# A change to a kernel

A Trainium2 kernel in Tile. Each change is traced through the code before it is run; then its result is given, and at the end why.

## The inputs

From the reference program:

~~~python
D_MODEL = 1024
BATCH = 1
SEQ = 2048
DEPTH = 1
DEC_BATCH = 8
DEC_SEQ = 4
PAST_LEN = 16384
PAGE_SIZE = 128
N_META = 16
D_MIX = D_MODEL
LRU_WIDTH = D_MIX // 2
LRU_HEADS = 8
LRU_HEAD_DIM = LRU_WIDTH // LRU_HEADS
LRU_C = 8.0
CONV_K = 4
SSD_INNER = D_MIX - LRU_WIDTH
SSD_HEAD_DIM = 64
SSD_HEADS = SSD_INNER // SSD_HEAD_DIM
SSD_GROUPS = 2
SSD_STATE = 128
SSD_CONV_DIM = SSD_INNER + 2 * SSD_GROUPS * SSD_STATE
SSD_CHUNK = 128
D_FF = 3 * D_MODEL
FFN_CONV_K = 3
P_IN = 2 * LRU_WIDTH + SSD_INNER + SSD_CONV_DIM + SSD_HEADS
EPS = 1e-6
kernel_name = "hymba_rglru_ssd_convffn_step"
_first_inputs = setup_inputs
_narrow_inputs = setup_inputs
~~~

The reference program's inputs, by name, type and shape:

~~~text
x_prompt: float32 [1, 2048, 1024]
x_sample: float32 [8, 4, 1024]
state_lru_conv: float32 [1, 8, 3, 512]
state_lru_h: float32 [1, 8, 512]
state_ssd_conv: float32 [1, 8, 3, 1024]
state_ssd: float32 [1, 8, 8, 64, 128]
state_ffn_conv: float32 [1, 8, 2, 6144]
meta_tokens: float32 [16, 1024]
norm_mix: float32 [1, 1024]
w_in: float32 [1, 1024, 2568]
lru_conv_w: float32 [1, 4, 512]
lru_conv_b: float32 [1, 512]
lru_wa: float32 [1, 8, 64, 64]
lru_ba: float32 [1, 512]
lru_wx: float32 [1, 8, 64, 64]
lru_bx: float32 [1, 512]
lru_a_param: float32 [1, 512]
lru_out_norm: float32 [1, 512]
ssd_conv_w: float32 [1, 4, 1024]
ssd_conv_b: float32 [1, 1024]
ssd_dt_bias: float32 [1, 8]
ssd_a_log: float32 [1, 8]
ssd_d: float32 [1, 8]
ssd_out_norm: float32 [1, 512]
w_out: float32 [1, 1024, 1024]
norm_ffn: float32 [1, 1024]
ffn_w_up: float32 [1, 1024, 6144]
ffn_conv_w: float32 [1, 3, 6144]
ffn_conv_b: float32 [1, 6144]
ffn_w_down: float32 [1, 3072, 1024]
norm_final: float32 [1024]
~~~

## The kernel

This version passes the check below.

~~~python
import contextlib
import math
import concourse.bass as bass
import concourse.tile as tile
from concourse import mybir
F32 = mybir.dt.float32
F32R = mybir.dt.float32r
BF16 = mybir.dt.bfloat16
AF = mybir.ActivationFunctionType
ALU = mybir.AluOpType
MUL, ADD, SUB, MAX = ALU.mult, ALU.add, ALU.subtract, ALU.max
PSUM = bass.MemoryType.PSUM
DRAM = bass.MemoryType.DRAM
P = 128
D = 1024
NS, NSS, NM = 8, 4, 16
SROWS = NS * NSS
MISC = SROWS + NM
NT = 16
EPS = 1e-6
GC1 = 0.044715
GC0 = math.sqrt(2.0 / math.pi)
PLAN_A = [["m", 0, 1], [2, 3, 4], [5, 6, 7], [8, 9, 10], [11, 12, 13], [14, 15]]
PLAN_B = [["m", 0, 1, 2, 3], [4, 5, 6, 7], [8, 9, 10, 11], [12, 13, 14, 15]]
NMAX = 384
SMALL = [("lcw", (4, 4)), ("lcb", (4,)), ("scw", (8, 4)), ("scb", (8,)), ("ba", (4,)), ("bx", (4,)), ("apar", (4,)), ("lon", (4,)), ("son", (4,)), ("dvec", (4,)), ("dtb", (8,)), ("alog", (8,)), ("st_lh", (4, 8)), ("st_lc", (4, 8, 3)), ("st_sc", (8, 8, 3)), ("w_dt", (8, 8)), ("U", (128,)), ("M1", (128,)), ("ones", (128,)), ("wa", (4, 128)), ("wx", (4, 128))]
SMALL_W = sum(math.prod(z) for _, z in SMALL)
NFMAX = 546
AHEAD = 2
START = len(PLAN_A[0])
START2 = 3 * START
GT_BUFS = 2
class Bag:
    pass
def build(tc, i, o):
    nc = tc.nc
    V, A, G, PE = nc.vector, nc.scalar, nc.gpsimd, nc.tensor
    ld = nc.sync.dma_start
    prog = []
    with contextlib.ExitStack() as es:
        es.enter_context(tc.manual_schedule(engines={mybir.EngineType.PE}))
        cp = es.enter_context(tc.tile_pool(name="const", bufs=1))
        wp = es.enter_context(tc.tile_pool(name="w", bufs=3))
        pp = es.enter_context(tc.tile_pool(name="ps", bufs=2, space=PSUM))
        hp = es.enter_context(tc.tile_pool(name="h", bufs=1))
        dp = es.enter_context(tc.tile_pool(name="scr", bufs=1, space=DRAM))
        phase = es.enter_context(contextlib.ExitStack())
        ident = cp.tile([P, P], F32, name="ident", tag="ident")
        gain = cp.tile([P, D], F32, name="gain", tag="gain")
        neghalf = cp.tile([P, 1], F32, name="neghalf", tag="neghalf")
        x2d = [dp.tile([P, D], F32, name=f"x2_{t}", tag=f"x2_{t}") for t in range(NT)]
        x2m = dp.tile([SROWS + 2, D], F32, name="x2_m", tag="x2_m")
        def psum(tag):
            return pp.tile([P, 512], F32, name=tag, tag=tag)
        def load_w(src):
            raw = wp.tile([P, 1024], F32, name="wraw", tag="wraw", bufs=2)
            ld(raw, src)
            return raw
        def split_w(raw):
            hi = wp.tile([P, 1024], F32R, name="whi", tag="whi")
            lo = wp.tile([P, 1024], F32R, name="wlo", tag="wlo")
            A.activation(hi, raw, AF.Copy)
            V.tensor_tensor(lo, raw, hi.bitcast(F32), op=SUB)
            return hi, lo, raw
        def mm3(ps, pairs):
            n = len(pairs)
            for k, ((lh, ll), (rh, rl)) in enumerate(pairs):
                PE.matmul(ps, lh, rh, start=(k == 0), stop=False)
                PE.matmul(ps, lh, rl, start=False, stop=False)
                PE.matmul(ps, ll, rh, start=False, stop=(k == n - 1))
        def group_mm(ps, w, h, n0, n1):
            mm3(ps[:, :n1 - n0], [((w[0][:, c * P:(c + 1) * P], w[1][:, c * P:(c + 1) * P]),
                                   (h[0][:, c, n0:n1], h[1][:, c, n0:n1])) for c in range(8)])
        def tile_mm(ps, w2, yh, yl, ks, off, T):
            prs = []
            for j, k in enumerate(ks):
                wh, wl, _ = w2[j // 2]
                ws = slice((j % 2) * 512, (j % 2) * 512 + 512)
                prs.append(((yh[:, k, off:off + T], yl[:, k, off:off + T]), (wh[:, ws], wl[:, ws])))
            mm3(ps[:T, :], prs)
        def rstd_tile():
            return hp.tile([P, 1], F32, name="rstd", tag="rstd", bufs=8)
        def sum_squares(x, rows, width):
            ss = hp.tile([P, 1], F32, name="nss", tag="nss", bufs=8)
            junk = hp.tile([P, D], BF16, name="junk", tag="junk", bufs=1)
            A.activation(junk[:rows, :width], x, AF.Square, accum_out=ss[:rows])
            return ss
        def rstd_of(ss, rows, width):
            r = rstd_tile()
            G.tensor_scalar(r[:rows], ss[:rows], 1.0 / width, EPS, op0=MUL, op1=ADD)
            G.tensor_tensor(r[:rows], r[:rows], neghalf[:rows], op=ALU.pow)
            return r
        class Normed:
            def __init__(self, tiles):
                self.tiles = tiles
                self.h = None
                self.x = {}
            def alloc(self):
                if self.h is None:
                    self.h = [hp.tile([P, 8, NFMAX], F32R, name=nm, tag=nm) for nm in ("hhi", "hlo")]
            def norm(self, q, also=None):
                src, off, rows = self.tiles[q]
                x = hp.tile([P, D], F32, name="x", tag="x", bufs=3)
                v = src()
                if v[1]:
                    ld(x[:rows], v[0])
                    if also:
                        also()
                    y = x
                else:
                    y = v[0]
                r = rstd_of(sum_squares(y[:rows], rows, D), rows, D)
                V.scalar_tensor_tensor(x[:rows], y[:rows], r[:rows], gain[:rows], op0=MUL, op1=MUL)
                self.x[q] = x
            def turn(self, q, half):
                self.alloc()
                x = self.x[q]
                _, off, rows = self.tiles[q]
                hhi, hlo = self.h
                c0 = 4 * half
                ps = psum("tr")
                for c in range(4):
                    PE.transpose(ps[:, c * rows:(c + 1) * rows], x[:rows, (c0 + c) * P:(c0 + c + 1) * P],
                                 ident[:rows, :rows])
                pv = ps[:, 0:4 * rows].rearrange("p (c t) -> p c t", c=4)
                hv = hhi[:, c0:c0 + 4, off:off + rows]
                A.activation(hv, pv, AF.Copy)
                V.tensor_tensor(hlo[:, c0:c0 + 4, off:off + rows], pv, hv.bitcast(F32), op=SUB)
        def add(fn, *srcs):
            prog.append((fn, srcs))
        def weave(main, side):
            for k, (fn, srcs) in enumerate(main):
                add(fn, *srcs)
                for task in side.get(k, ()):
                    add(task)
            assert all(k < len(main) for k in side)
        k = Bag()
        for nm, v in list(locals().items()):
            if nm != "k":
                setattr(k, nm, v)
        h_b = Normed(b_tiles(k, 0, None))
        phase_a(k, h_b)
        phase_b(k, h_b)
        flat = [s for fn, srcs in prog for s in srcs]
        raws, split, used = [], [], 0
        for n, (fn, srcs) in enumerate(prog):
            if n < START:
                fn()
                continue
            ahead = AHEAD if n >= START2 else 0
            while len(raws) < min(len(flat), used + len(srcs) + AHEAD):
                raws.append(load_w(flat[len(raws)]))
            while len(split) < min(len(flat), used + len(srcs) + ahead):
                split.append(split_w(raws[len(split)]))
            ws = split[used:used + len(srcs)]
            used += len(srcs)
            fn(*ws)
def b_tiles(k, si, acc):
    tiles, off = [], 0
    for q, t in enumerate(PLAN_B[si]):
        rows = SROWS + 2 if t == "m" else P
        if acc is None:
            tiles.append((lambda t=t: (k.x2m if t == "m" else k.x2d[t], True), off, rows))
        else:
            tiles.append((lambda q=q: (acc[q][1], False), off, rows))
        off += rows
    return tiles
def softplus_small(k, pool, x, n):
    V, A = k.V, k.A
    def t(nm):
        return pool.tile([P, n], F32, name=nm, tag="sp_" + nm + str(n), bufs=1)
    ax, e, s, s2, p = t("ax"), t("e"), t("s"), t("s2"), t("p")
    V.scalar_tensor_tensor(ax, x, -1.0, x, op0=MUL, op1=MAX)
    A.activation(e, ax, AF.Exp, scale=-1.0)
    V.tensor_scalar(s, e, 2.0, None, op0=ADD)
    V.reciprocal(s, s)
    V.tensor_tensor(s, s, e, op=MUL)
    V.tensor_tensor(s2, s, s, op=MUL)
    V.tensor_scalar(p, s2, 1.0 / 17, None, op0=MUL)
    for d in (15, 13, 11, 9, 7, 5, 3):
        V.scalar_tensor_tensor(p, p, 1.0 / d, s2, op0=ADD, op1=MUL)
    V.scalar_tensor_tensor(p, p, 1.0, s, op0=ADD, op1=MUL)
    V.tensor_scalar(ax, x, 0.0, None, op0=MAX)
    V.scalar_tensor_tensor(x, p, 2.0, ax, op0=MUL, op1=ADD)
G0 = 7 * NS
W0 = G0 + 3
def g7(z):
    return z[:, 0:G0].rearrange("p (b k) -> p b k", k=7)
def s4(z):
    return z.rearrange("p (b k) -> p b k", k=NSS)
def v8(z):
    return z.rearrange("p (h d) -> p h d", h=8)
def phase_a(k, h_b):
    V, A, G, PE, ld, i, o, psum, ident = k.V, k.A, k.G, k.PE, k.ld, k.i, k.o, k.psum, k.ident
    add, gain = k.add, k.gain
    c = {}
    E = Bag()
    def x_src(t):
        return i["x_misc"] if t == "m" else i["x_p"][t * P:(t + 1) * P, :]
    def columns(si):
        cols, off = [], 0
        for t in PLAN_A[si]:
            rows = MISC if t == "m" else P
            cols.append((t, off, rows))
            off += rows
        return cols, off
    norms = [k.Normed([(lambda t=t: (x_src(t), True), off, rows) for t, off, rows in columns(si)[0]])
             for si in range(len(PLAN_A))] + [h_b]
    def begin():
        ld(ident, i["ident"])
        ld(gain, i["gmix"])
    def setup():
        ca = k.phase.enter_context(k.tc.tile_pool(name="ca", bufs=1))
        sp = k.phase.enter_context(k.tc.tile_pool(name="sa", bufs=2))
        E.ca, E.sp = ca, sp
        packed = ca.tile([P, SMALL_W], F32, name="packed", tag="packed")
        ld(packed, i["small"])
        pos = 0
        for nm, shp in SMALL:
            w = math.prod(shp)
            v = packed[:, pos:pos + w]
            if len(shp) == 2:
                v = v.rearrange("p (a b) -> p a b", a=shp[0])
            elif len(shp) == 3:
                v = v.rearrange("p (a b c) -> p a b c", a=shp[0], b=shp[1])
            c[nm] = v
            pos += w
        for nm, shp in (("Um", [MISC, MISC]), ("M1m", [MISC, MISC]), ("bmask", [MISC, 9]), ("sel", [40, 8])):
            c[nm] = ca.tile(shp, F32, name=nm, tag=nm)
            ld(c[nm], i[nm])
        for nm, shp, dt in (("wdt", [P, 8, 40], F32R), ("k2", [P, 4], F32), ("nk2", [P, 4], F32), ("hc", [P, 4], F32),
                            ("o_lc", [P, 4, 9, 3], F32), ("o_lh", [P, 4, 9], F32), ("o_sc", [P, 8, 9, 3], F32),
                            ("halo", [P, 12, 3], F32)):
            c[nm] = ca.tile(shp, dt, name=nm, tag=nm)
        wdt, wraw = c["wdt"], c["w_dt"]
        zt = sp.tile([P, 8, 40], F32, name="zt", tag="R")
        G.memset(zt, 0.0)
        V.tensor_copy(wdt, zt)
        V.tensor_copy(wdt[:, :, 0:8], wraw)
        V.tensor_tensor(wdt[:, :, 32:40], wraw, wdt[:, :, 0:8].bitcast(F32), op=SUB)
        A.activation(c["alog"], c["alog"], AF.Exp)
        V.tensor_scalar(c["alog"], c["alog"], -1.0, None, op0=MUL)
        for nm, f in (("scw", 0.5), ("scb", 0.5), ("ba", 0.5), ("bx", 0.5), ("apar", -1.0)):
            V.tensor_scalar(c[nm], c[nm], f, None, op0=MUL)
        softplus_small(k, sp, c["apar"], 4)
        V.tensor_scalar(c["k2"], c["apar"], -4.0, None, op0=MUL)
        V.tensor_scalar(c["nk2"], c["apar"], 4.0, None, op0=MUL)
    G.memset(k.neghalf, -0.5)
    for q in range(len(norms[0].tiles)):
        add(lambda q=q: norms[0].norm(q, begin if q == 0 else None))
    for q in range(len(norms[0].tiles)):
        add(lambda q=q: norms[0].turn(q, 0))
        add(lambda q=q: norms[0].turn(q, 1))
    add(setup)
    for si in range(len(PLAN_A)):
        phase_a_tile(k, E, c, si, columns(si), norms[si], norms[si + 1], x_src)
    def end():
        for nm in ("o_lc", "o_lh", "o_sc"):
            ld(o[nm], c[nm])
        ld(o["o_sp"], E.S)
    add(end)
def phase_a_tile(k, E, c, si, columns, norm, norm2, x_src):
    V, A, G, PE, ld, i, o, psum, ident = k.V, k.A, k.G, k.PE, k.ld, k.i, k.o, k.psum, k.ident
    first, last = si == 0, si == len(PLAN_A) - 1
    cols, N = columns
    nt = len(cols)
    W = (W0 + N - SROWS) if first else N + 3
    NC = W - 3
    main, side = [], {}
    T_ = Bag()
    def at(slot, fn, *args):
        side.setdefault(slot, []).append(lambda: fn(*args))
    def tmp(nm, width=NMAX + 3, bufs=2, rows=P, tag=None):
        return E.sp.tile([rows, width], F32, name=nm, tag=tag or nm, bufs=bufs)
    def project(w):
        ps = psum("mm")
        k.group_mm(ps, w, norm.h, 0, N)
        return ps
    def conv(g, ps, w, b, st, st_out):
        buf = tmp("xr", bufs=3)
        if first:
            b8 = g7(buf)
            G.tensor_copy(b8[:, :, 0:3], st)
            G.memset(buf[:, G0:W0], 0.0)
            A.activation(b8[:, :, 3:7], s4(ps[:, 0:SROWS]), AF.Copy)
            A.activation(buf[:, W0:W], ps[:, SROWS:N], AF.Copy)
            G.tensor_copy(st_out[:, 0:NS, :], b8[:, :, 4:7])
        else:
            G.tensor_copy(buf[:, 0:3], c["halo"][:, g, :])
            A.activation(buf[:, 3:W], ps[:, :N], AF.Copy)
        G.tensor_copy(st_out[:, NS, :] if last else c["halo"][:, g, :], buf[:, W - 3:W])
        cv = tmp("cv", bufs=3)
        A.activation(cv[:, 3:W], buf[:, 3:W], AF.Identity, scale=w[:, 3:4], bias=b)
        for t in (2, 1, 0):
            V.scalar_tensor_tensor(cv[:, 3:W], buf[:, t:t + NC], w[:, t:t + 1], cv[:, 3:W], op0=MUL, op1=ADD)
        return cv
    def dt_main():
        hhi, hlo = norm.h
        ps = psum("mm")
        for z in range(8):
            PE.matmul(ps[:40, :N], c["wdt"][:, z, :], hhi[:, z, :N], start=(z == 0), stop=False)
            PE.matmul(ps[:40, :N], c["wdt"][:, z, :], hlo[:, z, :N], start=False, stop=(z == 7))
        T_.dtT = tmp("dtT", NMAX, rows=40, tag="gq")
        A.activation(T_.dtT[:, :N], ps[:40, :N], AF.Copy)
    def dt_turn():
        dt = T_.dt = E.sp.tile([P, 3, 8], F32, name="dt", tag="dt")
        if first:
            G.memset(dt, 0.0)
        ps = psum("yy")
        for q, (t, off, T) in enumerate(cols):
            PE.matmul(ps[:T, q * 8:(q + 1) * 8], T_.dtT[:, off:off + T], c["sel"], start=True, stop=True)
        for q, (t, off, T) in enumerate(cols):
            V.tensor_tensor(dt[:T, q, :], ps[:T, q * 8:(q + 1) * 8], c["dtb"][:T], op=ADD)
        softplus_small(k, E.sp, dt.rearrange("p a b -> p (a b)")[:, :nt * 8], nt * 8)
        T_.dtA = E.sp.tile([P, 3, 8], F32, name="dtA", tag="dtA")
        V.tensor_tensor(T_.dtA[:, :nt, :], dt[:, :nt, :], c["alog"][:, None, :].to_broadcast([P, nt, 8]), op=MUL)
    def masks(q):
        return (c["Um"], c["M1m"]) if cols[q][0] == "m" else (c["U"], c["M1"])
    def decays():
        z0 = 1 if first else 0
        n = (nt - z0) * 8
        dA = T_.dtA[:, z0:nt, :].rearrange("p a b -> p (a b)")
        ps = psum("yy")
        for z, m in enumerate((c["U"], c["M1"], c["ones"])):
            PE.matmul(ps[:, z * n:(z + 1) * n], m, dA, start=True, stop=True)
        ex = tmp("ex", 72)
        A.activation(ex[:, 0:3 * n], ps[:, 0:3 * n], AF.Exp)
        T_.ex = {}
        for q in range(z0, nt):
            T_.ex[q] = [ex[:, z * n + (q - z0) * 8:z * n + (q - z0) * 8 + 8] for z in range(3)]
        if first:
            T = MISC
            dm = E.sp.tile([T, 9, 8], F32, name="dtm", tag="dtm", bufs=1)
            V.tensor_tensor(dm, T_.dtA[:T, 0, None, :].to_broadcast([T, 9, 8]),
                            c["bmask"][:, :, None].to_broadcast([T, 9, 8]), op=MUL)
            ps = psum("yy")
            PE.matmul(ps[:T, 0:8], c["Um"], T_.dtA[:T, 0, :], start=True, stop=True)
            PE.matmul(ps[:T, 8:16], c["M1m"], T_.dtA[:T, 0, :], start=True, stop=True)
            PE.matmul(ps[:, 16:88], c["ones"][:T, :], dm.rearrange("p a b -> p (a b)"), start=True, stop=True)
            ex = tmp("exm", 88, bufs=1)
            A.activation(ex[:T, 0:16], ps[:T, 0:16], AF.Exp)
            A.activation(ex[:, 16:88], ps[:, 16:88], AF.Exp)
            T_.ex[0] = [ex[:T, 0:8], ex[:T, 8:16], ex[:, 16:88]]
    T_.L = {}
    def make_R(q):
        T = cols[q][2]
        R = T_.L[q] = tmp("R", 8 * P)
        G.tensor_tensor(R[:T, 0:8 * T].rearrange("p (h t) -> p h t", h=8),
                        masks(q)[0][:, None, :].to_broadcast([T, 8, T]),
                        T_.dtA[:T, q, :, None].to_broadcast([T, 8, T]), op=MUL)
    def seg(q):
        T = cols[q][2]
        R = T_.L[q]
        for g in range(2):
            gs = slice(g * 4 * T, (g + 1) * 4 * T)
            ps = psum("sg")
            PE.matmul(ps[:T, 0:4 * T], masks(q)[1], R[:T, gs], start=True, stop=True)
            A.activation(R[:T, gs], ps[:T, 0:4 * T], AF.Exp)
    T_.xbc = []
    def xbc_main(j):
        def fn(w):
            cv = conv(4 + j, project(w), c["scw"][:, j, :], c["scb"][:, j:j + 1], c["st_sc"][:, j], c["o_sc"][:, j])
            th = tmp("th", bufs=3)
            A.activation(th[:, 3:W], cv[:, 3:W], AF.Tanh)
            xo = tmp(f"xbc{j}", NMAX, bufs=1)
            if first:
                V.scalar_tensor_tensor(s4(xo[:, 0:SROWS]), g7(th)[:, :, 3:7], 1.0, g7(cv)[:, :, 3:7], op0=ADD, op1=MUL)
                V.scalar_tensor_tensor(xo[:, SROWS:N], th[:, W0:W], 1.0, cv[:, W0:W], op0=ADD, op1=MUL)
            else:
                V.scalar_tensor_tensor(xo[:, :N], th[:, 3:W], 1.0, cv[:, 3:W], op0=ADD, op1=MUL)
            T_.xbc.append(xo)
        return fn
    T_.q = [Bag() for _ in cols]
    def chunk2(q):
        t, off, T = cols[q]
        Q, xbc, dt = T_.q[q], T_.xbc, T_.dt
        cs_ = slice(off, off + T)
        L3 = T_.L[q][:T, 0:8 * T].rearrange("p (h t) -> p h t", h=8)
        Q.ecs, Q.ede, Q.etot = T_.ex[q]
        psx = psum("tr")
        for j in range(4):
            PE.transpose(psx[:T, j * P:(j + 1) * P], xbc[j][:, cs_], ident)
        psg = psum("tr")
        for g in range(2):
            PE.matmul(psg[:T, g * T:(g + 1) * T], xbc[4 + g][:, cs_], xbc[6 + g][:, cs_], start=True, stop=True)
        for g in range(2):
            PE.transpose(psg[:T, 256 + g * P:256 + (g + 1) * P], xbc[4 + g][:, cs_], ident)
        Gm = E.sp.tile([P, 2, P], F32, name="Gm", tag="Gm", bufs=1)
        V.tensor_tensor(Gm[:T, :, :T], psg[:T, 0:2 * T].rearrange("p (g t) -> p g t", g=2),
                        masks(q)[0][:, None, :].to_broadcast([T, 2, T]), op=MUL)
        Q.xdt, Q.xdd, Q.bt = tmp("xdt", 512, bufs=1), tmp("xdd", 512, bufs=1), tmp("bt", 256, bufs=1)
        V.tensor_tensor(v8(Q.xdt[:T]), v8(psx[:T, :]), dt[:T, q, :, None].to_broadcast([T, 8, 64]), op=MUL)
        A.activation(Q.bt[:T], psg[:T, 256:512], AF.Copy)
        for g in range(2):
            V.tensor_tensor(L3[:, 4 * g:4 * g + 4, :], L3[:, 4 * g:4 * g + 4, :],
                            Gm[:T, g, None, :T].to_broadcast([T, 4, T]), op=MUL)
        G.tensor_tensor(v8(Q.xdd[:T]), v8(Q.xdt[:T]), Q.ede[:, :, None].to_broadcast([T, 8, 64]), op=MUL)
        Q.L3 = L3
    def gsl(g):
        return slice(256 * g, 256 * g + 256)
    def misc_blocks(b0, b1):
        t, off, T = cols[0]
        Q, xbc = T_.q[0], T_.xbc
        if b0 == 0:
            Q.psi, Q.psi2 = psum("yy"), psum("sg")
            Q.cm = []
            for g in range(2):
                cm = tmp("cm", NMAX, bufs=GT_BUFS, tag="gt").rearrange("p (b t) -> p b t", b=NS)
                Q.cm.append(cm)
                G.memset(cm, 0.0)
                for b in range(NS):
                    A.activation(cm[:, b, 4 * b:4 * b + 4], xbc[6 + g][:, off + 4 * b:off + 4 * b + 4], AF.Copy)
        for b in range(b0, b1):
            bm = tmp("bm", NMAX, rows=MISC, tag="gq")[:, 0:256]
            V.tensor_scalar(bm, Q.bt[:T], c["bmask"][:, b:b + 1], None, op0=MUL)
            psn = psum("tr")
            for g in range(2):
                PE.matmul(psn[:, gsl(g)], bm[:, g * P:(g + 1) * P], Q.xdd[:T, gsl(g)], start=True, stop=True)
            if b == NS:
                E.S = tmp("S", 512)
                V.tensor_copy(E.S, psn)
                continue
            s = tmp("sst", 512, bufs=3, tag="xo")
            ld(s, i["st_ss"][b])
            for g in range(2):
                PE.matmul((Q.psi2 if g else Q.psi)[:T, 0:256], Q.cm[g][:, b, :], s[:, gsl(g)],
                          start=(b == 0), stop=(b == NS - 1))
            tot = Q.etot[:, 8 * b:8 * b + 8]
            G.tensor_tensor(v8(s[:, :]), v8(s[:, :]), tot[:, :, None].to_broadcast([P, 8, 64]), op=MUL)
            V.tensor_tensor(s, s, psn, op=ADD)
            ld(o["o_ss"][b], s)
    def chunk3(q):
        t, off, T = cols[q]
        Q, xbc = T_.q[q], T_.xbc
        psy = psum("yy")
        for h in range(8):
            PE.matmul(psy[:T, h * 64:(h + 1) * 64], Q.L3[:, h, :], Q.xdt[:T, h * 64:(h + 1) * 64], start=True, stop=True)
        yt = Q.yt = tmp("yt", 512, bufs=1)
        if t == "m":
            for g, z in enumerate((Q.psi, Q.psi2)):
                V.tensor_tensor(yt[:T, gsl(g)].rearrange("p (h d) -> p h d", h=4), z[:T, 0:256].rearrange("p (h d) -> p h d", h=4),
                                Q.ecs[:, 4 * g:4 * g + 4, None].to_broadcast([T, 4, 64]), op=MUL)
        else:
            psi = psum("yy")
            for g in range(2):
                PE.matmul(psi[:T, gsl(g)], xbc[6 + g][:, off:off + T], E.S[:, gsl(g)], start=True, stop=True)
            V.tensor_tensor(v8(yt[:T]), v8(psi[:T, :]), Q.ecs[:, :, None].to_broadcast([T, 8, 64]), op=MUL)
        V.tensor_tensor(yt[:T], yt[:T], psy[:T, :], op=ADD)
        if t != "m":
            Q.S2 = tmp("S", 512)
            G.tensor_tensor(v8(Q.S2[:, :]), v8(E.S[:, :]), Q.etot[:, :, None].to_broadcast([P, 8, 64]), op=MUL)
    def chunk4(q):
        t, off, T = cols[q]
        Q, xbc = T_.q[q], T_.xbc
        if q == 0:
            T_.ys = E.sp.tile([P, 4, NMAX], F32, name="ys", tag="ys", bufs=1)
        if t != "m":
            psn = psum("yy")
            for g in range(2):
                PE.matmul(psn[:, gsl(g)], Q.bt[:T, g * P:(g + 1) * P], Q.xdd[:T, gsl(g)], start=True, stop=True)
            V.tensor_tensor(Q.S2, Q.S2, psn, op=ADD)
            E.S = Q.S2
        pst = psum("tr")
        for j in range(4):
            PE.transpose(pst[:, j * T:(j + 1) * T], Q.yt[:T, j * P:(j + 1) * P], ident[:T, :T])
        for j in range(4):
            V.scalar_tensor_tensor(T_.ys[:, j, off:off + T], xbc[j][:, off:off + T], c["dvec"][:, j:j + 1],
                                   pst[:, j * T:(j + 1) * T], op0=MUL, op1=ADD)
    T_.xc, T_.h = {}, []
    def lru_main(j):
        def fn(w):
            T_.xc[j] = conv(j, project(w), c["lcw"][:, j, :], c["lcb"][:, j:j + 1], c["st_lc"][:, j], c["o_lc"][:, j])
        return fn
    def lru_gates(j):
        if j == 0:
            T_.a4 = E.sp.tile([P, 4, NMAX + 3], F32, name="a4", tag="a4", bufs=1)
            T_.m4 = E.sp.tile([P, 4, NMAX + 3], F32, name="m4", tag="m4", bufs=1)
        a4, m4, xc, k2, nk2 = T_.a4, T_.m4, T_.xc[j], c["k2"][:, j:j + 1], c["nk2"][:, j:j + 1]
        xi = tmp(f"xi{j}", bufs=1)
        th, thi = tmp("th", bufs=3), tmp("th", bufs=3)
        psa, psx = psum("sg"), psum("sg")
        PE.matmul(psa[:, :NC], c["wa"][:, j, :], xc[:, 3:W], start=True, stop=True)
        PE.matmul(psx[:, :NC], c["wx"][:, j, :], xc[:, 3:W], start=True, stop=True)
        A.activation(th[:, 3:W], psa[:, :NC], AF.Tanh, scale=0.5, bias=c["ba"][:, j:j + 1])
        A.activation(thi[:, 3:W], psx[:, :NC], AF.Tanh, scale=0.5, bias=c["bx"][:, j:j + 1])
        A.activation(a4[:, j, 3:W], th[:, 3:W], AF.Exp, scale=k2, bias=k2)
        A.activation(th[:, 3:W], th[:, 3:W], AF.Tanh, scale=nk2, bias=nk2)
        V.scalar_tensor_tensor(xi[:, 3:W], thi[:, 3:W], 1.0, xc[:, 3:W], op0=ADD, op1=MUL)
        G.tensor_tensor(thi[:, 3:W], a4[:, j, 3:W], a4[:, j, 3:W], op=MUL)
        V.scalar_tensor_tensor(m4[:, j, 3:W], thi[:, 3:W], 1.0, th[:, 3:W], op0=ADD, op1=MUL)
        T_.h.append(xi)
    def lru_scan():
        a4, m4, hc = T_.a4, T_.m4, c["hc"]
        A.activation(m4[:, :, 3:W], m4[:, :, 3:W], AF.Sqrt)
        for j in range(4):
            h = T_.h[j]
            V.scalar_tensor_tensor(m4[:, j, 3:W], h[:, 3:W], 0.5, m4[:, j, 3:W], op0=MUL, op1=MUL)
            if first:
                G.memset(g7(a4[:, j])[:, :, 2:3], 0.0)
                G.tensor_copy(g7(m4[:, j])[:, :, 2:3], c["st_lh"][:, j, :, None])
                for z in (a4, m4):
                    G.memset(z[:, j, W0 - 1:W0], 0.0)
                V.tensor_tensor_scan(h[:, 2:W], a4[:, j, 2:W], m4[:, j, 2:W], 0.0, op0=MUL, op1=ADD)
                G.tensor_copy(c["o_lh"][:, j, 0:NS, None], g7(h)[:, :, 6:7])
            else:
                V.tensor_tensor_scan(h[:, 3:W], a4[:, j, 3:W], m4[:, j, 3:W], hc[:, j:j + 1], op0=MUL, op1=ADD)
            G.tensor_copy(hc[:, j:j + 1], h[:, W - 1:W])
            if last:
                G.tensor_copy(c["o_lh"][:, j, NS:NS + 1], h[:, W - 1:W])
    def finish(part, j, y, gv):
        if part == 0 and j == 0:
            T_.y = [E.sp.tile([P, 8, NMAX], F32R, name=nm, tag=nm, bufs=1) for nm in ("yhi", "ylo")]
            T_.sacc = [tmp(f"sacc{z}", NMAX, bufs=1) for z in range(2)]
        yhi, ylo = T_.y
        sacc = T_.sacc[part]
        z = 4 * part + j
        A.activation(yhi[:, z, :N], y, AF.Identity, scale=gv[:, j:j + 1])
        V.scalar_tensor_tensor(ylo[:, z, :N], y, gv[:, j:j + 1], yhi[:, z, :N].bitcast(F32), op0=MUL, op1=SUB)
        if j == 0:
            A.activation(sacc[:, :N], y, AF.Square)
        else:
            sq = tmp("gq", NMAX)
            A.activation(sq[:, :N], y, AF.Square)
            G.tensor_tensor(sacc[:, :N], sacc[:, :N], sq[:, :N], op=ADD)
    def gate_main(j):
        def fn(w):
            ps = project(w)
            gt, sq = tmp("gt", NMAX, bufs=GT_BUFS), tmp("gq", NMAX)
            T_.gt = getattr(T_, "gt", {})
            T_.gt[j] = gt
            A.activation(gt[:, :N], ps[:, :N], AF.Copy)
            A.activation(sq[:, :N], ps[:, :N], AF.Square)
            V.scalar_tensor_tensor(sq[:, :N], sq[:, :N], 1.0 / GC1, gt[:, :N], op0=ADD, op1=MUL)
            A.activation(sq[:, :N], sq[:, :N], AF.Tanh, scale=GC0 * GC1)
            V.scalar_tensor_tensor(gt[:, :N], sq[:, :N], 1.0, gt[:, :N], op0=ADD, op1=MUL)
        return fn
    def lru_out(j):
        gt, h = T_.gt[j], T_.h[j]
        if first:
            V.scalar_tensor_tensor(s4(gt[:, 0:SROWS]), s4(gt[:, 0:SROWS]), 0.5, g7(h)[:, :, 3:7], op0=MUL, op1=MUL)
            V.scalar_tensor_tensor(gt[:, SROWS:N], gt[:, SROWS:N], 0.5, h[:, W0:W], op0=MUL, op1=MUL)
        else:
            V.scalar_tensor_tensor(gt[:, :N], gt[:, :N], 0.5, h[:, 3:W], op0=MUL, op1=MUL)
        finish(0, j, gt[:, :N], c["lon"])
    def z_main(j):
        def fn(w):
            ps = project(w)
            gt, sq = tmp("gt", NMAX, bufs=GT_BUFS), tmp("gq", NMAX)
            T_.gt[j] = gt
            A.activation(gt[:, :N], ps[:, :N], AF.Copy)
            A.activation(sq[:, :N], ps[:, :N], AF.Tanh, scale=0.5)
            V.scalar_tensor_tensor(gt[:, :N], sq[:, :N], 1.0, gt[:, :N], op0=ADD, op1=MUL)
        return fn
    def ssd_out(j):
        y = T_.ys[:, j, :N]
        V.scalar_tensor_tensor(y, T_.gt[j][:, :N], 0.5, y, op0=MUL, op1=MUL)
        finish(1, j, y, c["son"])
    T_.rs = {}
    def out_rstd(part):
        ps = psum("yy")
        for q, (t, off, T) in enumerate(cols):
            PE.matmul(ps[:T, q:q + 1], T_.sacc[part][:, off:off + T], c["ones"][:, 0:1], start=True, stop=True)
        for q, (t, off, T) in enumerate(cols):
            r = T_.rs[part, q] = k.hp.tile([P, 1], F32, name="ors", tag="ors", bufs=8)
            V.tensor_scalar(r[:T], ps[:T, q:q + 1], 1.0 / 512, EPS, op0=MUL, op1=ADD)
            G.tensor_tensor(r[:T], r[:T], k.neghalf[:T], op=ALU.pow)
    T_.xo = {}
    def out_main(half, part, q):
        hcol = slice(half * 512, half * 512 + 512)
        def fn(*w):
            t, off, T = cols[q]
            if w:
                T_.w2 = w
            if part == 0:
                x = T_.xo[q] = tmp("xo", 512, bufs=3)
                ld(x[:T], x_src(t)[:, hcol])
            ps = psum("mm")
            k.tile_mm(ps, T_.w2, T_.y[0], T_.y[1], range(4 * part, 4 * part + 4), off, T)
            x = T_.xo[q]
            V.scalar_tensor_tensor(x[:T], ps[:T, :], T_.rs[part, q][:T], x[:T], op0=MUL, op1=ADD)
            if part == 1:
                if t == "m":
                    ld(k.x2m[0:SROWS, hcol], x[0:SROWS, :])
                    ld(k.x2m[SROWS:SROWS + 2, hcol], x[MISC - 2:MISC, :])
                else:
                    ld(k.x2d[t][:, hcol], x)
        return fn
    main.append((dt_main, ()))
    for j in range(8):
        main.append((xbc_main(j), (i["w_in"][12 + j],)))
    for j in range(4):
        main.append((lru_main(j), (i["w_in"][j],)))
    for j in range(4):
        main.append((gate_main(j), (i["w_in"][4 + j],)))
    for j in range(4):
        main.append((z_main(j), (i["w_in"][8 + j],)))
    for half in range(2):
        for part in range(2):
            for q in range(nt):
                main.append((out_main(half, part, q), () if q else tuple(i["w_out"][half, part, z] for z in range(2))))
    at(1, dt_turn)
    at(2, make_R, 0)
    at(5, decays)
    at(3, make_R, 1)
    at(6, seg, 0)
    at(8, seg, 1)
    for j in range(4):
        at(10 + j, lru_gates, j)
    at(14, lru_scan)
    for j in range(4):
        at(14 + j, lru_out, j)
    for q in range(nt):
        s0 = 10 + 3 * q
        at(s0, chunk2, q)
        if q == 0 and first:
            for z in range(3):
                at(s0 + z, misc_blocks, 3 * z, 3 * z + 3)
            at(s0 + 2, chunk3, q)
            at(s0 + 3, chunk4, q)
        else:
            at(s0 + 1, chunk3, q)
            at(s0 + 2, chunk4, q)
        if q + 2 < nt:
            at(s0 + 2, make_R, q + 2)
            at(s0 + 4, seg, q + 2)
    at(18, out_rstd, 0)
    for j in range(4):
        at(18 + j, ssd_out, j)
    at(20 + nt, out_rstd, 1)
    nn = len(norm2.tiles)
    if last:
        at(14, ld, k.gain, i["gffn"])
    for q in range(min(3, nn)):
        at(15 + q, norm2.norm, q)
    tail = len(main) - 21
    for z in range(2 * nn):
        slot = 21 + min(tail - 1, 1 + (z * (tail - 1)) // (2 * nn))
        at(slot, norm2.turn, z // 2, z % 2)
        if z % 2 and z // 2 + 3 < nn:
            at(slot, norm2.norm, z // 2 + 3)
    k.weave(main, side)
F0 = 6 * NS
UW = F0 + 2 + 512
NB = 4
NBLK = 24 // NB
def phase_b(k, h_b):
    V, A, G, PE, ld, i, o, psum = k.V, k.A, k.G, k.PE, k.ld, k.i, k.o, k.psum
    c = {}
    E = Bag()
    def setup():
        k.phase.close()
        cb = k.phase.enter_context(k.tc.tile_pool(name="cb", bufs=1))
        E.sp = k.phase.enter_context(k.tc.tile_pool(name="sb", bufs=2))
        for nm, shp in (("fcw", [P, 48, 3]), ("fcb", [P, 48]), ("st_fc", [P, 48, NS, 2]), ("gfin", [P, D]), ("sel4", [P, SROWS])):
            c[nm] = cb.tile(shp, F32, name=nm, tag=nm)
            ld(c[nm], i[nm])
        c["o_fc"] = cb.tile([P, 48, 9, 2], F32, name="o_fc", tag="o_fc")
    def tmp(nm, width, bufs):
        return E.sp.tile([P, width], F32, name=nm, tag=nm, bufs=bufs)
    k.add(setup)
    S = []
    for si in range(len(PLAN_B)):
        t = Bag()
        t.si, t.first = si, si == 0
        t.rows = [SROWS + 2 if z == "m" else P for z in PLAN_B[si]]
        t.N = sum(t.rows)
        t.W = F0 + 2 + (t.N - SROWS - 2) if t.first else t.N + 2
        t.NP = t.N - SROWS - 2 if t.first else t.N
        t.acc = []
        t.norm = h_b if t.first else k.Normed(b_tiles(k, si, t.acc))
        t.p, t.ss = {}, {}
        S.append(t)
    def load_acc(t, q):
        z = PLAN_B[t.si][q]
        x = tmp("acc", D, 9)
        ld(x[:t.rows[q]], k.x2m if z == "m" else k.x2d[z])
        t.acc.append((z, x))
    def up(t, g, tag, w):
        u = tmp("u", UW, 4)
        u6 = u[:, 0:F0].rearrange("p (b k) -> p b k", k=6)
        N, W, o_fc = t.N, t.W, c["o_fc"]
        if t.first:
            G.tensor_copy(u6[:, :, 0:2], c["st_fc"][:, g])
        else:
            G.tensor_copy(u[:, 0:2], o_fc[:, g, NS, :])
        for n0, n1 in ([(0, N)] if N <= 512 else [(0, 274), (274, N)]):
            ps = psum(tag)
            k.group_mm(ps, w, t.norm.h, n0, n1)
            if not t.first:
                A.activation(u[:, 2:W], ps[:, :N], AF.Copy)
            elif n0 == 0:
                A.activation(u6[:, :, 2:6], s4(ps[:, 0:SROWS]), AF.Copy)
                A.activation(u[:, F0:F0 + n1 - SROWS], ps[:, SROWS:n1], AF.Copy)
            else:
                A.activation(u[:, F0 + n0 - SROWS:W], ps[:, :n1 - n0], AF.Copy)
        if t.first:
            G.tensor_copy(o_fc[:, g, 0:NS, :], u6[:, :, 4:6])
        G.tensor_copy(o_fc[:, g, NS, :], u[:, W - 2:W])
        cv = tmp("c", UW, 4)
        fcw = c["fcw"]
        A.activation(cv[:, 2:W], u[:, 2:W], AF.Identity, scale=fcw[:, g, 2:3], bias=c["fcb"][:, g:g + 1])
        for z in (1, 0):
            V.scalar_tensor_tensor(cv[:, 2:W], u[:, z:z + W - 2], fcw[:, g, z:z + 1], cv[:, 2:W], op0=MUL, op1=ADD)
        return cv
    def up_g(t, kk):
        def fn(w):
            cg = up(t, kk, "mm", w)
            A.activation(cg[:, 2:t.W], cg[:, 2:t.W], AF.Gelu_apprx_tanh)
            t.cg = cg
        return fn
    def up_v(t, kk):
        def fn(w):
            cv = up(t, 24 + kk, "yy", w)
            cg, W, NP = t.cg, t.W, t.NP
            b, j = kk // NB, kk % NB
            if j == 0:
                t.p[b] = [E.sp.tile([P, NB, 512], F32R, name=nm, tag=nm, bufs=2) for nm in ("phi", "plo")]
                if t.first:
                    t.p[b].append(E.sp.tile([P, NB, SROWS], F32, name="pm", tag="pm", bufs=2))
            phi, plo = t.p[b][:2]
            p = tmp("p", 512, 2)
            if t.first:
                v6 = lambda z: z[:, 0:F0].rearrange("p (b k) -> p b k", k=6)[:, :, 2:6]
                V.tensor_tensor(s4(t.p[b][2][:, j, :]), v6(cg), v6(cv), op=MUL)
                V.tensor_tensor(p[:, :NP], cg[:, F0 + 2:W], cv[:, F0 + 2:W], op=MUL)
            else:
                V.tensor_tensor(p[:, :NP], cg[:, 2:W], cv[:, 2:W], op=MUL)
            V.tensor_copy(phi[:, j, :NP], p[:, :NP])
            V.tensor_tensor(plo[:, j, :NP], p[:, :NP], phi[:, j, :NP].bitcast(F32), op=SUB)
        return fn
    def down(t, b, half, q, off):
        def fn(*w):
            if w:
                t.w2 = w
            z, x = t.acc[q]
            ps = psum("sg")
            if z == "m":
                samples(t, b, half, ps, x)
                return
            rows = P
            k.tile_mm(ps, t.w2, t.p[b][0], t.p[b][1], range(NB), off, rows)
            xv = x[:rows, half * 512:half * 512 + 512]
            V.tensor_tensor(xv, xv, ps[:rows, :], op=ADD)
            if b == NBLK - 1:
                t.ss[q, half] = k.sum_squares(xv, rows, 512)
        return fn
    def store(t, q):
        z, x = t.acc[q]
        rows = SROWS if z == "m" else P
        ss = [t.ss[q, h] for h in range(2)]
        r = k.rstd_tile()
        G.tensor_scalar(r[:rows], ss[0][:rows], 1.0 / D, EPS, op0=MUL, op1=ADD)
        G.tensor_scalar(r[:rows], ss[1][:rows], 1.0 / D, r[:rows], op0=MUL, op1=ADD)
        G.tensor_tensor(r[:rows], r[:rows], k.neghalf[:rows], op=ALU.pow)
        dst = o["y_s"] if z == "m" else o["y_p"][z * P:(z + 1) * P, :]
        for h in range(2):
            hs = slice(h * 512, h * 512 + 512)
            V.scalar_tensor_tensor(x[:rows, hs], x[:rows, hs], r[:rows], c["gfin"][:rows, hs], op0=MUL, op1=MUL)
            ld(dst[:, hs], x[:rows, hs])
    def samples(t, b, half, ps, x):
        hs = slice(half * 512, half * 512 + 512)
        for j in range(NB):
            PE.matmul(ps[SROWS * j:SROWS * (j + 1), :], t.p[b][2][:, j, :],
                      t.w2[j // 2][2][:, (j % 2) * 512:(j % 2) * 512 + 512], start=True, stop=True)
        if b == 0:
            if half == 0:
                t.sacc = tmp("sacc", D, 1)
            V.tensor_copy(t.sacc[:, hs], ps)
        else:
            V.tensor_tensor(t.sacc[:, hs], t.sacc[:, hs], ps, op=ADD)
        if b == NBLK - 1 and half == 1:
            for h in range(2):
                hs = slice(h * 512, h * 512 + 512)
                ps = psum("sg")
                PE.matmul(ps[:SROWS, :], c["sel4"], t.sacc[:, hs], start=True, stop=True)
                V.tensor_tensor(x[:SROWS, hs], x[:SROWS, hs], ps[:SROWS, :], op=ADD)
                t.ss[0, h] = k.sum_squares(x[:SROWS, hs], SROWS, 512)
    def ups(t, b):
        r = []
        for kk in range(b * NB, (b + 1) * NB):
            r.append((up_g(t, kk), (i["w_up"][kk],)))
            r.append((up_v(t, kk), (i["w_up"][24 + kk],)))
        return r
    def downs(t, b):
        r = []
        last = len(PLAN_B[t.si]) - 1
        for half in range(2):
            off = 0
            for q, z in enumerate(PLAN_B[t.si]):
                if b == NBLK - 1 and half == 1 and q > 1:
                    r.append((lambda q=q: store(t, q - 2), ()))
                r.append((down(t, b, half, q, off),
                          () if q else tuple(i["w_down"][half, b * NB // 2 + y] for y in range(NB // 2))))
                off += 0 if z == "m" else P
        if b == NBLK - 1:
            for q in (last - 1, last):
                r.append((lambda q=q: store(t, q), ()))
        return r
    work = [(t, b) for t in S for b in range(NBLK)]
    for q in range(len(S[0].rows)):
        k.add(lambda q=q: load_acc(S[0], q))
    for fn, srcs in ups(*work[0]):
        k.add(fn, *srcs)
    for n, (t, b) in enumerate(work):
        dn = downs(t, b)
        nxt = ups(*work[n + 1]) if n + 1 < len(work) else []
        if b == NBLK - 1 and nxt:
            t2 = work[n + 1][0]
            nq, nq0 = len(t2.rows), len(t.rows)
            for z, (fn, srcs) in enumerate(dn):
                k.add(fn, *srcs)
                lo, hi = (min(2 * nq, y * 2 * nq // (2 * nq0 - 1)) for y in (z, z + 1))
                for y in range(lo, hi):
                    k.add(lambda y=y, t2=t2: t2.norm.turn(y // 2, y % 2))
                    if y % 2 and y // 2 + 3 < nq:
                        k.add(lambda y=y, t2=t2: t2.norm.norm(y // 2 + 3))
            for fn, srcs in nxt:
                k.add(fn, *srcs)
            continue
        if b == NBLK - 2 and t.si + 1 < len(S):
            t2 = S[t.si + 1]
            for q in range(len(t2.rows)):
                k.add(lambda q=q, t2=t2: load_acc(t2, q))
            for q in range(min(3, len(t2.rows))):
                k.add(lambda q=q, t2=t2: t2.norm.norm(q))
        h = len(dn) // 2
        for fn, srcs in nxt[:4] + dn[:h] + nxt[4:] + dn[h:]:
            k.add(fn, *srcs)
    k.add(lambda: ld(o["o_fc"], c["o_fc"]))
OUTS = {
    "y_p": (2048, D), "y_s": (SROWS, D), "o_lc": (P, 4, 9, 3), "o_lh": (P, 4, 9), "o_sc": (P, 8, 9, 3),
    "o_sp": (P, 512), "o_ss": (NS, P, 512), "o_fc": (P, 48, 9, 2),
}
def layout(inp):
    import numpy as np
    inp = {k: np.asarray(v) for k, v in inp.items()}
    f = np.float32
    a = {}
    def chan(v, g):
        return v.reshape((g, P) + v.shape[1:]).swapaxes(0, 1)
    a["x_p"] = inp["x_prompt"][0]
    a["x_misc"] = np.concatenate([inp["x_sample"].reshape(SROWS, D), inp["meta_tokens"]], 0)
    w_in = inp["w_in"][0]
    a["w_in"] = w_in[:, :2560].reshape(8, P, 20, P).transpose(2, 1, 0, 3).reshape(20, P, 1024)
    a["w_dt"] = w_in[:, 2560:].reshape(8, P, 8).transpose(1, 0, 2)
    a["w_up"] = inp["ffn_w_up"][0].reshape(8, P, 48, P).transpose(2, 1, 0, 3).reshape(48, P, 1024)
    a["w_down"] = inp["ffn_w_down"][0].reshape(12, 2, P, 2, 512).transpose(3, 0, 2, 1, 4).reshape(2, 12, P, 1024)
    a["w_out"] = inp["w_out"][0].reshape(2, 2, 2, P, 2, 512).transpose(4, 0, 1, 3, 2, 5).reshape(2, 2, 2, P, 1024)
    a["gmix"] = np.broadcast_to(inp["norm_mix"][0], (P, D))
    a["gffn"] = np.broadcast_to(inp["norm_ffn"][0], (P, D))
    a["gfin"] = np.broadcast_to(inp["norm_final"], (P, D))
    a["lcw"] = chan(inp["lru_conv_w"][0].T, 4)
    a["lcb"] = chan(inp["lru_conv_b"][0], 4)
    a["scw"] = chan(inp["ssd_conv_w"][0].T, 8)
    a["scb"] = chan(inp["ssd_conv_b"][0], 8)
    a["fcw"] = chan(inp["ffn_conv_w"][0].T, 48)
    a["fcb"] = chan(inp["ffn_conv_b"][0], 48)
    a["ba"] = chan(inp["lru_ba"][0], 4)
    a["bx"] = chan(inp["lru_bx"][0], 4)
    a["apar"] = chan(inp["lru_a_param"][0], 4)
    a["lon"] = chan(inp["lru_out_norm"][0], 4)
    a["son"] = chan(inp["ssd_out_norm"][0], 4)
    a["dvec"] = chan(np.repeat(inp["ssd_d"][0], 64), 4)
    a["dtb"] = np.broadcast_to(inp["ssd_dt_bias"][0], (P, 8))
    a["alog"] = np.broadcast_to(inp["ssd_a_log"][0], (P, 8))
    for nm, w in (("wa", inp["lru_wa"][0]), ("wx", inp["lru_wx"][0])):
        b = np.zeros((P, 4, P), w.dtype)
        for h in range(8):
            s = slice((h % 2) * 64, (h % 2) * 64 + 64)
            b[s, h // 2, s] = w[h]
        a[nm] = b
    a["st_lc"] = inp["state_lru_conv"][0].reshape(NS, 3, 4, P).transpose(3, 2, 0, 1)
    a["st_lh"] = inp["state_lru_h"][0].reshape(NS, 4, P).transpose(2, 1, 0)
    a["st_sc"] = inp["state_ssd_conv"][0].reshape(NS, 3, 8, P).transpose(3, 2, 0, 1)
    a["st_ss"] = inp["state_ssd"][0].reshape(NS, 512, P).transpose(0, 2, 1)
    a["st_fc"] = inp["state_ffn_conv"][0].reshape(NS, 2, 48, P).transpose(3, 2, 0, 1)
    idx = np.arange(P)
    a["ident"] = np.eye(P, dtype=f)
    a["U"] = (idx[:, None] <= idx[None, :]).astype(f)
    a["M1"] = (idx[:, None] > idx[None, :]).astype(f)
    a["ones"] = np.ones((P, P), f)
    blk = np.concatenate([np.arange(SROWS) // NSS, np.full(NM, NS)])
    same = (blk[:, None] == blk[None, :]).astype(f)
    a["Um"] = a["U"][:MISC, :MISC] * same
    a["M1m"] = a["M1"][:MISC, :MISC] * same
    a["bmask"] = (blk[:, None] == np.arange(9)[None, :]).astype(f)
    sel = np.zeros((40, 8), f)
    sel[np.arange(8), np.arange(8)] = 1
    sel[32 + np.arange(8), np.arange(8)] = 1
    a["sel"] = sel
    a["sel4"] = np.tile(np.eye(SROWS, dtype=f), (P // SROWS, 1))
    a["small"] = np.concatenate([a.pop(k).reshape(P, -1) for k, _ in SMALL], 1)
    return {k: np.ascontiguousarray(v) for k, v in a.items()}
def unlayout(r):
    import numpy as np
    def seq(z, k):
        z = np.asarray(z).reshape(P, -1, 9, k).transpose(2, 3, 1, 0).reshape(9, k, -1)
        return z[NS][None, None], z[:NS][None]
    p_lc, s_lc = seq(r["o_lc"], 3)
    p_sc, s_sc = seq(r["o_sc"], 3)
    p_fc, s_fc = seq(r["o_fc"], 2)
    lh = np.asarray(r["o_lh"]).transpose(2, 1, 0).reshape(9, 512)
    sps = np.asarray(r["o_sp"]).T.reshape(1, 1, 8, 64, P)
    sss = np.asarray(r["o_ss"]).transpose(0, 2, 1).reshape(1, NS, 8, 64, P)
    out = (np.asarray(r["y_p"])[None], np.asarray(r["y_s"]).reshape(NS, NSS, D),
           p_lc, lh[NS][None, None], p_sc, sps, p_fc, s_lc, lh[:NS][None], s_sc, sss, s_fc)
    return tuple(np.ascontiguousarray(z) for z in out)
def kernel(**inputs):
    import concourse.bacc as _bacc
    from concourse.bass_utils import run_bass_kernel_spmd as _run
    arrays = layout(inputs)
    nc = _bacc.Bacc("TRN2", target_bir_lowering=False, num_devices=1)
    i = {k: nc.dram_tensor("in_" + k, a.shape, mybir.dt.from_np(a.dtype), kind="ExternalInput").ap()
         for k, a in arrays.items()}
    o = {k: nc.dram_tensor("out_" + k, s, F32, kind="ExternalOutput").ap() for k, s in OUTS.items()}
    with tile.TileContext(nc) as tc:
        build(tc, i, o)
    r = _run(nc, [{"in_" + k: a for k, a in arrays.items()}], core_ids=[0]).results[0]
    return unlayout({k: r["out_" + k] for k in OUTS})
~~~

## The check

Each version is built for the chip and then run in the instruction-level simulator with its race detector on. The run must end, and the outputs must be finite and agree with the reference within bounds. A version can fail by a data race, a semaphore race, a deadlock, NaN or inf, wrong values, a read of memory that it has not written, or a refusal by the build. The simulator fills memory that was never written with NaN and refuses most reads of bytes that still belong to an earlier tile. Tile gives a tile its slot at its first write; tiles of one tag take their slots in the order in which the code first writes them, while other ready work may be reordered; a deadlock over slots is found when the kernel is built.

## Change 1, to the kernel above

~~~diff
--- before.py
+++ after.py
@@ -138,15 +138,21 @@
         for nm, v in list(locals().items()):
             if nm != "k":
                 setattr(k, nm, v)
+        k.tail = lambda: None
         h_b = Normed(b_tiles(k, 0, None))
         phase_a(k, h_b)
         phase_b(k, h_b)
         flat = [s for fn, srcs in prog for s in srcs]
         raws, split, used = [], [], 0
+        begin = contextlib.ExitStack()
+        order = {mybir.EngineType.DVE, mybir.EngineType.Activation, mybir.EngineType.Pool}
+        begin.enter_context(tc.manual_schedule(engines=order))
         for n, (fn, srcs) in enumerate(prog):
             if n < START:
                 fn()
                 continue
+            if n == START2:
+                begin.close()
             ahead = AHEAD if n >= START2 else 0
             while len(raws) < min(len(flat), used + len(srcs) + AHEAD):
                 raws.append(load_w(flat[len(raws)]))
@@ -154,6 +160,9 @@
                 split.append(split_w(raws[len(split)]))
             ws = split[used:used + len(srcs)]
             used += len(srcs)
+            if fn is k.tail:
+                end = es.enter_context(tc.manual_schedule(engines=order))
+                continue
             fn(*ws)
 def b_tiles(k, si, acc):
     tiles, off = [], 0
@@ -402,10 +411,10 @@
         t, off, T = cols[0]
         Q, xbc = T_.q[0], T_.xbc
         if b0 == 0:
-            Q.psi, Q.psi2 = psum("yy"), psum("sg")
+            Q.psi, Q.psi2 = psum("yy"), psum("yy")
             Q.cm = []
             for g in range(2):
-                cm = tmp("cm", NMAX, bufs=GT_BUFS, tag="gt").rearrange("p (b t) -> p b t", b=NS)
+                cm = tmp("cm", NMAX, bufs=1, tag=f"sacc{g}").rearrange("p (b t) -> p b t", b=NS)
                 Q.cm.append(cm)
                 G.memset(cm, 0.0)
                 for b in range(NS):
@@ -432,7 +441,7 @@
     def chunk3(q):
         t, off, T = cols[q]
         Q, xbc = T_.q[q], T_.xbc
-        psy = psum("yy")
+        psy = psum("sg" if t == "m" else "yy")
         for h in range(8):
             PE.matmul(psy[:T, h * 64:(h + 1) * 64], Q.L3[:, h, :], Q.xdt[:T, h * 64:(h + 1) * 64], start=True, stop=True)
         yt = Q.yt = tmp("yt", 512, bufs=1)
@@ -598,11 +607,12 @@
         for part in range(2):
             for q in range(nt):
                 main.append((out_main(half, part, q), () if q else tuple(i["w_out"][half, part, z] for z in range(2))))
+    f = int(first)
     at(1, dt_turn)
     at(2, make_R, 0)
-    at(5, decays)
+    at(5 + f, decays)
     at(3, make_R, 1)
-    at(6, seg, 0)
+    at(6 + f, seg, 0)
     at(8, seg, 1)
     for j in range(4):
         at(10 + j, lru_gates, j)
@@ -610,13 +620,13 @@
     for j in range(4):
         at(14 + j, lru_out, j)
     for q in range(nt):
-        s0 = 10 + 3 * q
+        s0 = 10 + 3 * q + (f if q else 0)
         at(s0, chunk2, q)
         if q == 0 and first:
             for z in range(3):
-                at(s0 + z, misc_blocks, 3 * z, 3 * z + 3)
-            at(s0 + 2, chunk3, q)
-            at(s0 + 3, chunk4, q)
+                at(s0 + z + 1, misc_blocks, 3 * z, 3 * z + 3)
+            at(s0 + 3, chunk3, q)
+            at(s0 + 4, chunk4, q)
         else:
             at(s0 + 1, chunk3, q)
             at(s0 + 2, chunk4, q)
@@ -804,6 +814,8 @@
     for n, (t, b) in enumerate(work):
         dn = downs(t, b)
         nxt = ups(*work[n + 1]) if n + 1 < len(work) else []
+        if n + 1 == len(work):
+            k.add(k.tail)
         if b == NBLK - 1 and nxt:
             t2 = work[n + 1][0]
             nq, nq0 = len(t2.rows), len(t.rows)
~~~

### Trace

1. The hunks in order.
 - `k.tail = lambda: None` is set on the Bag after the locals are copied.
 - The replay loop gets `begin`, a manual schedule over DVE, Activation and Pool, entered before the loop and closed at `n == START2` (12).
 - `fn is k.tail` enters the same manual schedule until `es` ends.
 - `misc_blocks`: `Q.psi2` moves from tag "sg" to "yy"; the two `cm` tiles move from "gt" to "sacc0" and "sacc1" with bufs=1.
 - `chunk3`: the "m" case takes `psy` from "sg".
 - Slots: for the first tile, decays moves 5→6, seg 0 6→7, chunks of q>0 move by 1, misc blocks to s0+1..s0+3, chunk3 to s0+3, chunk4 to s0+4.
 - `phase_b` adds `k.tail` before the last work item.

2. Does `k.tail` work by identity? `k.add(k.tail)` stores the same lambda object, and `fn is k.tail` matches it. `add` with no sources gives `srcs=()`, so the `flat` accounting is unchanged. `k.tail` is set before `phase_b`. `end` is unused. `es` closes the schedule in LIFO order, before `phase` and the pools. Closed.

3. Does nesting hold? The outer schedule covers PE; the inner covers three other engines. `begin` is entered before the loop and closed at n=12. `START = len(PLAN_A[0])` = 3, so START2 = 9, not 12; this corrects step 1. Program entries: 0–2 norm, 3–8 turn (three tiles, two halves), 9 setup, 10 dt_main. So `begin` closes exactly before setup, which is where `phase` enters pools "ca" and "sa". No pool is opened within `begin`. How the context treats nested engine sets is not printed; the verdict cannot rest there.

4. In the begin section, could code order on three engines deadlock? `G.memset(k.neghalf)` is emitted while building `phase_a`, before `begin`. Entries 0–2 each run: load x, Square on Activation, Pool's two ops, one DVE op. x has 3 slots, three tiles. Then at n=3, `ahead`=0, so raws are loaded (2 with `AHEAD`), and no split occurs since `used + len(srcs) + 0` is 0. Turn: transposes into "tr" (2 slots), Activation copy, DVE subtract. All are in producer-before-consumer order, and each tile that reuses a slot here is first written after the last use of the tile it replaces, so code order is acyclic. Raws: two wraw loads at bufs=2, no waiting on an unwritten release. Closed.

5. The tail: the last work item is b=5 of tile 3. `nxt` is empty, so the else path adds downs and stores, then `o_fc`. During this, splits run ahead: A.activation and V.tensor_tensor for weights, emitted in code order before their use. `whi` and `wlo` have 3 slots, `wraw` 2. Per pair of w_down sources: with AHEAD 2, split length reaches used+2+2 = 4 slots needed against 3. At the first down of a half: `split` must reach used+4, so the fourth `whi` is emitted by Activation before the matmuls of that fn are emitted. Its slot needs release of the tile three earlier. The first of the current pair is w[used]; w[used+3] takes the slot of w[used], whose readers are the matmuls of all q in this half. Under in-order Activation, does anything before those matmuls on Activation sit behind the blocked split?

6. Run it. Half 0, q=0: sources A,B; the loop splits A,B (probably already done), C, D. D's `whi` needs A's slot, three tiles apart. A's last read is by q=3's matmuls of half 0. In code order D's `A.activation(hi...)` stands before `down(q=0)`. Activation blocks at D until q=3's matmul of half 0. What do those need? PE: `psum("sg")` with 2 slots. q=2's matmul needs slot of q=0 released by the DVE `V.tensor_tensor(xv, xv, ps)`. On DVE, D's `lo` subtraction stands before that add in code order, and D's `lo` reads D's `hi`, which Activation has not written. So DVE, under manual order, stalls at D's `lo`; the add for q=0 never runs; PE's q=2 matmul waits on its slot; A is never released. A cycle, if D is emitted within the tail schedule.

7. Is D emitted inside the tail? D is the fourth of the w_down sources of the last item: half 0 has 2 sources (A,B), half 1 has 2 (C,D). `flat` ends with A,B,C,D. The tail entry itself has `srcs=()`, and its while loop runs before `fn is k.tail`: `used + 0 + 2` covers A,B, already out by the earlier entries. The previous entries are the item's predecessor downs with `nxt` = ups of the last block, handled in order `nxt[:4] + dn[:h] + nxt[4:] + dn[h:]`; the last entries are dn[h:] without sources, giving A,B. After the tail, the first down (q=0, half 0) has 2 sources: min(len(flat), used+4) gives C and D, emitted now, after the schedule is entered.

8. Check the slots. `wp` has bufs=3; `whi` tags rotate over 3: A, B, C, D. C takes the slot of the tile before A, the last pair's second tile Z of the predecessor's half 1, whose matmuls are emitted earlier; released. D takes A's. A is used by `tile_mm` with `w2[j // 2]`, j=0,1, for all four q of half 0: PLAN_B[3] has 4 tiles, no "m". "sg" has bufs=2. Before the change, DVE and Activation could be reordered so that the q=0 add passes D's split; the passing code closes this by that freedom.

9. Does `k.tail` entry's placement of `manual_schedule` mean program order for these engines? PE already runs under the same call. Its name and the hunk's `order` set say so. If order is kept per engine, DVE holds D's `lo` before the q=0 add. `lo` of D also has its own slot wait on A's `lo`, read by the same matmuls. Does `raw` matter? `wraw` bufs=2: D's raw takes B's slot, released by B's `lo`; fine for half 0.

10. Could q=3's matmul proceed without DVE? It needs a third and fourth "sg" slot; the two older "sg" tiles are freed by adds, but q=0 and q=1 take the only two slots, and q=2 needs q=0's add. No route round it. Earlier adds of the predecessor stand before D and drain.

11. Remaining places, briefly. psi and psi2 fill both "yy" slots from slot 11 to 13. Decays at 6 precede them; `psy` for "m" is in "sg"; chunk3 at 13 reads psi, after misc at 13 in append order. `lru_gates` use "sg" pairs, freed by Activation. For q=1, s0=14, `psum("yy")` follows chunk3's reads. chunk4(0) at 14 is appended before chunk2(1). `cm` at sacc tags: 8×48=384 columns, released by the psi matmuls before `finish` writes sacc at 14. `seg(0)` at 7 precedes `chunk2` at 10; `ex` from decays at 6. No fault appears.

12. Weighing: the tail's ordered DVE and Activation meet a fourth split needing a slot freed only by matmuls that need a later DVE add. That cycle is certain if order is strict, and would be found at build as a slot deadlock. The forecast is a deadlock.

Verdict before the run: it deadlocks (chance of passing: 12 in 100).

### Result

The version deadlocked.

~~~text
DeadlockException: Deadlock detected!
Tile whi_22391 (needed by I-22393, InstActivation from kernel.py::62) is waiting for a slot of tag 'whi' (without tag= or offset=, a tile's tag is its name) of pool 'w' (bufs=3); all of that tag's slots are held by whi_22317, whi_22321, whi_22387.
Tile sg_22429 (needed by I-22430, InstMatmult from kernel.py::68) is waiting for a slot of tag 'sg' (without tag= or offset=, a tile's tag is its name) of pool 'ps' (bufs=2); all of that tag's slots are held by sg_22395, sg_22412.
If the tiles on a line above must be live at the same time, raise bufs= for their tag or give some of them another tag.
  line 928, in kernel: with tile.TileContext(nc) as tc:
~~~

## Trying a fix

Steps 5 to 8 found it. `whi_22391` is D, the fourth split; `whi_22317` and `whi_22321` are A and B, `whi_22387` is C. `sg_22395` and `sg_22412` await adds queued behind D's `lo`; `sg_22429` is q=2. A repair must place D's split after half 0.

~~~diff
--- before.py
+++ after.py
@@ -145,4 +145,5 @@
         flat = [s for fn, srcs in prog for s in srcs]
         raws, split, used = [], [], 0
+        depth = AHEAD
         begin = contextlib.ExitStack()
         order = {mybir.EngineType.DVE, mybir.EngineType.Activation, mybir.EngineType.Pool}
@@ -154,5 +155,5 @@
             if n == START2:
                 begin.close()
-            ahead = AHEAD if n >= START2 else 0
+            ahead = depth if n >= START2 else 0
             while len(raws) < min(len(flat), used + len(srcs) + AHEAD):
                 raws.append(load_w(flat[len(raws)]))
@@ -163,4 +164,5 @@
             if fn is k.tail:
                 end = es.enter_context(tc.manual_schedule(engines=order))
+                depth = AHEAD - 1
                 continue
             fn(*ws)
~~~

In the tail, half 0 now splits only C, so A, B and C fill the three slots. D is split at half 1's first entry, after every half 0 matmul and add in code order, so its wait on A points backwards. Slot use does not grow; the eight `nss` tiles of the tail just fit `bufs=8`. The remaining risk is a race or wrong value that the build's stop hid, perhaps in the moved `cm` and `psi` tiles. Chance of passing: 86 in 100.

The patched version read memory that it had not written, or went out of bounds.

~~~text
RuntimeError: Attempt to read data for sbuf tensor ys_1215 (id: 191) accessed memory that's partially uninitialized
~~~

### A second try, on top of the first

The first fault is gone: the build passes, and a second fault, hidden by its stop, shows. Reading `ys_1215` meets columns never written. In the first tile `PLAN_A[0]` has three entries, so for q=2 the change's `s0 = 10 + 3 * q + (f if q else 0)` gives 17 and puts `chunk4` in slot 19. `ssd_out(0)` stands in slot 18 and reads `T_.ys[:, j, :N]`, q=2's columns included. Before the change, s0 was 16 and `chunk4(2)` was appended to slot 18 ahead of `ssd_out(0)`. A repair must write all columns first. Delaying `ssd_out` would put it behind the `z_main` that reuses its `gt` slot. Shifting only q=1, which follows the delayed misc chunk, avoids that. Step 11 missed q=2.

~~~diff
--- before.py
+++ after.py
@@ -623,5 +623,5 @@
         at(14 + j, lru_out, j)
     for q in range(nt):
-        s0 = 10 + 3 * q + (f if q else 0)
+        s0 = 10 + 3 * q + (f if q == 1 else 0)
         at(s0, chunk2, q)
         if q == 0 and first:
~~~

Chunk q=2 returns to slots 16 to 18. Appends follow q, so `chunk4(1)` still precedes `chunk2(2)` in slot 16, and `chunk4(2)` precedes `ssd_out(0)` in slot 18. The single `xdt`, `xdd`, `bt` and `yt` tiles are read before their reuse, and `E.S` is updated before `chunk3(2)`. The denser slot 16 takes three "tr" tiles, in code order. A later race or value fault could still be hidden. Chance of passing: 88 in 100.

The patched version passed the check.

The run confirms both repairs together: the build ends and the outputs agree, though the patched version was not run on a chip. The patch cures both faults. It gives up one split of lookahead in the tail, so D's split no longer precedes half 0's downs, and the change's one-slot shift for q=2. The tail's manual schedule and the other moves stay; the last run tested them only together. The first try's "A repair must place D's split after half 0" is too strict. It would do for D's split to stand behind the adds of q=0 and q=1, which free the "sg" slots for q=2 and q=3, and the message itself also names a higher `bufs=`.

## Why change 1 failed

A manual schedule makes a blocked prefetch on a listed engine hold back all work written after it on that engine inside the region. `whi` has `bufs=3`, and the pair in use together with a lookahead of two tiles needs four. Before the change, only PE kept code order, so DVE could run the adds ahead of the blocked split.

The second fault has its own rule: a reader has to stand, in code order, after the writers of every part that it reads. The dependencies are drawn from that order, so a write placed later cannot serve the read. `ssd_out(j)` takes all `N` columns of `ys` at its `j`, and each `chunk4` writes one chunk's columns. Before the change, both met in slot 18 with the chunk appended first; the shift of one slot used up that margin.

On a chip. The build stops while the instructions are being ordered, so no program exists and nothing reaches a chip.

The trace in hindsight. Steps 6 to 8 decided the deadlock: D's slot, DVE's blocked `lo`, and the two "sg" slots.

Step 1 is false in "`n == START2` (12)"; `START2 = 3 * START` is 9, as step 3 corrects. Step 3 first repeats it in "closed at n=12".

Step 7 is false in "the last entries are dn[h:] without sources": the first of them, the predecessor's half 1, q=0 down, has two sources, and it is at that entry that the loop splits A and B.

Step 11 is false in "No fault appears": it follows the shift for q=0 and q=1 but not for q=2, whose `chunk4` lands after the first `ssd_out`.

The first result settles step 9's doubt about program order for these engines.

To carry over. When a manual schedule is switched on for engines that also run prefetched work, count the tiles in use and the prefetched tiles against `bufs` at each entry after the switch, and check whether a blocked prefetch stands, on an ordered engine, ahead of any operation that the release of its slot depends on. When slots are shifted, follow the last chunk to its first reader too.
